# A change to a kernel

A Trainium2 kernel in Tile. Each change is traced through the code before it is run; then its result is given, and at the end why.

## The inputs

From the reference program:

~~~python
D_MODEL = 1024
BATCH = 1
SEQ = 256
DEPTH = 2
CTX_LEN = 256
GRID_W = 64
MLA_HEADS = 8
MLA_NOPE = 64
MLA_ROPE = 32
MLA_V = 64
MLA_QK = MLA_NOPE + MLA_ROPE
Q_LORA = 768
KV_LORA = 256
NA_HEADS = 8
NA_DIM = 64
NA_KH = 8
NA_KW = 16
D_FF = 4 * D_MODEL
N_BRANCH = 2
ROPE_BASE = 10000.0
ROPE_PAIRS = MLA_ROPE // 4
EPS = 1e-6
Q_BLOCK = 128
OFF_CQ = N_BRANCH * D_MODEL
OFF_CKV = OFF_CQ + Q_LORA
OFF_KR = OFF_CKV + KV_LORA
OFF_NA = OFF_KR + MLA_ROPE
IN_COLS = OFF_NA + 3 * NA_HEADS * NA_DIM
N_MEM = 256
GROUP_WIDTH = 512
D_MIX = 4 * GROUP_WIDTH
NORM_EPS = 1e-6
RET_HEADS = 4
RET_HEAD_DIM = 128
RET_CHUNK = 128
SSD_HEADS = 8
SSD_HEAD_DIM = 64
SSD_GROUPS = 2
SSD_STATE = 128
SSD_CONV = 4
SSD_CHUNK = 128
SSD_BC = SSD_GROUPS * SSD_STATE
SSD_CONV_DIM = GROUP_WIDTH + 2 * SSD_BC
SSD_NORM_GROUP = GROUP_WIDTH // SSD_GROUPS
DT_MIN = 1e-3
DT_MAX = 1e-1
A_INIT_MIN = 1.0
A_INIT_MAX = 16.0
SB_HEADS = 4
SB_HEAD_DIM = 128
SB_BLOCK = 128
MEM_HEADS = 4
MEM_HEAD_DIM = 128
def setup_inputs(seed=0):
    out = dict(first_inputs(seed))
    for name, value in second_inputs(seed + 1).items():
        if name != "x":
            out[name + "_2"] = value
    return out
def setup_inputs(seed=0):
    import zlib
    import numpy as np
    out = dict(_drawn_inputs(seed))
    spreads = {}
    factors = {'g_qa': 8.0,
     'g_mla_q': 8.0,
     'g_mla_k': 8.0,
     'g_na_q': 8.0,
     'g_na_k': 8.0,
     'rpb': 8.0,
     'pre_norm_g_2': 2.781,
     'post_norm_g_2': 4.782,
     'conv_b_2': 4.294,
     'd_skip_2': 200.0,
     'ssd_norm_g_2': 18.338,
     'mem_norm_g_2': 8.0}
    for name, (base, spread) in spreads.items():
        noise = np.random.default_rng([zlib.crc32(name.encode()), seed]).standard_normal(out[name].shape)
        drawn = base * np.exp(spread * noise) if base else spread * noise
        out[name] = jnp.asarray(drawn.astype(out[name].dtype))
    for name, factor in factors.items():
        out[name] = (out[name] * factor).astype(out[name].dtype)
    return out
~~~

## The kernel

This version passes the check below. Parts that the changes do not touch are left out, as marked.

~~~python
import numpy as np
import concourse.bass as bass
import concourse.tile as tile
from concourse import bacc as _bacc
from concourse import mybir
from concourse.bass_utils import run_bass_kernel_spmd
F32 = mybir.dt.float32
F32R = mybir.dt.float32r
I32 = mybir.dt.int32
AF = mybir.ActivationFunctionType
ALU = mybir.AluOpType
AX = mybir.AxisListType
PSUM = bass.MemoryType.PSUM
P = 128
EPS = 1e-6
WMAX = 1088
PC1 = 140
PC2 = 88
RSQRT_SEED = 0x5F3759DF
NEG = -1.0e30
LEAD = ((2600, 4000), (3000, 4000), (2600, 4000), (3000, 4000))
MLA_NS = (300, 420)
NA_NS = (310, 285)
class Body:
    def __init__(self, tc, a):
        self.tc, self.nc, self.a = tc, tc.nc, a
        self.n = 0
        self.fill = []
        self.bg = []
        self.credit = 0
        self.early = None
    def tl(self, pool, shape, dt, tag, bufs=None):
        self.n += 1
        kw = {} if bufs is None else {"bufs": bufs}
        return pool.tile(list(shape), dt, tag=tag, name=f"{tag}_{self.n}", **kw)
    def psum(self, tag, bufs):
        return self.tl(self.pp, [P, 512], F32, tag, bufs)
    def acc(self):
        return self.psum("acc", 3)
    def tp(self):
        return self.psum("tp", 3)
    def sc(self):
        return self.psum("s", 2)
    def mm(self, out, lhsT, rhs, start=True, stop=True):
        self.nc.tensor.matmul(out, lhsT, rhs, start=start, stop=stop)
    def mm3(self, out, a, b, start, stop):
        self.mm(out, a[0], b[1], start, False)
        self.mm(out, a[1], b[0], False, False)
        self.mm(out, a[0], b[0], False, stop)
    def tt(self, out, a, b, op):
        self.nc.vector.tensor_tensor(out, a, b, op)
    def stt(self, out, a, s, b, op0, op1):
        self.nc.vector.scalar_tensor_tensor(out, a, s, b, op0, op1)
    def ts(self, out, a, s1, s2, op0, op1=None):
        if op1 is None:
            self.nc.vector.tensor_scalar(out, a, s1, None, op0)
        else:
            self.nc.vector.tensor_scalar(out, a, s1, s2, op0, op1)
    def act(self, out, a, f, **kw):
        self.nc.scalar.activation(out, a, f, **kw)
    def copy(self, out, a):
        self.act(out, a, AF.Copy)
    def split(self, hi, lo, src):
        self.act(hi, src, AF.Copy)
        self.tt(lo, src, hi, ALU.subtract)
    def scaled(self, hi, lo, x, g):
        self.act(hi, x, AF.Identity, scale=g)
        self.stt(lo, x, g, hi, ALU.mult, ALU.subtract)
    def pair(self, pool, tag, t, bufs=None, parts=P):
        if t == 512:
            return (
                self.tl(pool, [P, 512], F32R, tag, bufs)[:parts],
                self.tl(pool, [P, 512], F32R, tag, bufs)[:parts],
            )
        x = self.tl(pool, [P, 512], F32R, tag, bufs)
        return x[:parts, 0:t], x[:parts, t : 2 * t]
    def load_w(self, src, n):
        raw = self.tl(self.wp, [P, WMAX], F32, "raw", 3)
        self.nc.sync.dma_start(raw[:, :n], src)
        hi = self.tl(self.wp, [P, WMAX], F32R, "whi", 3)
        lo = self.tl(self.wp, [P, WMAX], F32R, "wlo", 3)
        self.split(hi[:, :n], lo[:, :n], raw[:, :n])
        return hi, lo
    def hook(self, n=1):
        for _ in range(n):
            if self.fill:
                self.fill.pop(0)()
    def step(self, ns):
        self.credit += ns
        while self.credit > 0 and self.bg:
            d = next(self.bg[0], None)
            if d is None:
                self.bg.pop(0)
            else:
                self.credit -= d
    def flush(self):
        self.step(1.0e9)
        self.credit = 0
    def run(self, gen):
        for _ in gen:
            pass
    def later(self, f, *args):
        yield from f(*args)
    def weave(self, threads, depth, ns):
        threads, active = list(threads), []
        while threads or active:
            if threads and len(active) < depth:
                active.append(threads.pop(0))
            for th in list(active):
                if next(th, True):
                    active.remove(th)
                self.step(ns)
    def gemm_s(self, *args, **kw):
        self.run(self.gen_s(*args, **kw))
    def gemm_a(self, *args, **kw):
        self.run(self.gen_a(*args, **kw))
    def gen_s(self, src, kts, xs, t, evac, fill=0, m=1):
        w = self.load_w(src, len(kts) * P * m)
        w = [x[:, : len(kts) * P * m].rearrange("p (k c) -> p k c", k=len(kts)) for x in w]
        for o in range(m):
            acc = self.acc()[:, :t]
            for i, k in enumerate(kts):
                self.mm3(
                    acc,
                    (w[0][:, i, o * P : (o + 1) * P], w[1][:, i, o * P : (o + 1) * P]),
                    xs[k],
                    i == 0,
                    i == len(kts) - 1,
                )
                if i < len(kts) - 1:
                    yield 1.25 * t
            evac(o, acc)
            yield 1.25 * t
        self.hook(fill)
    def lockstep(self, evacs, kts, xs, t):
        ws, accs = [], []
        for w in self.ready:
            ws.append([x[:, : len(kts) * P].rearrange("p (k c) -> p k c", k=len(kts)) for x in w])
            accs.append(self.acc()[:, :t])
        for i, k in enumerate(kts):
            for w, acc in zip(ws, accs):
                self.mm3(acc, (w[0][:, i, :], w[1][:, i, :]), xs[k], i == 0, i == len(kts) - 1)
        for evac, acc in zip(evacs, accs):
            evac(0, acc)
    def gen_a(self, srcs, kpc, cols, xs, tiles, evac, fill=0, lock=False):
        ws = []
        for s in srcs:
            w = self.load_w(s, kpc * cols)
            ws.append([x[:, : kpc * cols].rearrange("p (k c) -> p k c", k=kpc) for x in w])
        last = len(srcs) * kpc - 1
        for i in range(0, len(tiles), 2):
            grp = tiles[i : i + 2]
            accs = [self.acc()[:, :cols] for _ in grp]
            for c, w in enumerate(ws):
                order = [(t, acc, k) for t, acc in zip(grp, accs) for k in range(kpc)]
                if lock:
                    order.sort(key=lambda x: x[2])
                for t, acc, k in order:
                    kk = c * kpc + k
                    xa = (xs[kk][0][:, t[0] : t[0] + P], xs[kk][1][:, t[0] : t[0] + P])
                    self.mm3(acc, xa, (w[0][:, k, :], w[1][:, k, :]), kk == 0, kk == last)
                    if kk == last:
                        evac(t[1], acc)
                    yield 1.25 * cols
        self.hook(fill)
    def rsqrt(self, src, shape, mul, add):
        nc, pool = self.nc, self.sp
        n = int(np.prod(shape[1:]))
        def t(dt=F32):
            x = self.tl(pool, [P, 32], dt, "rs", 10)[:, :n]
            return x.rearrange("p (a b) -> p a b", a=shape[1]) if len(shape) == 3 else x
        v, y, q, w = t(), t(), t(), t()
        self.ts(v, src, mul, add, ALU.mult, ALU.add)
# ... lines 174 to 179 left out
        self.tt(q, y, y, ALU.mult)
        self.stt(q, q, -0.5, v, ALU.mult, ALU.mult)
        self.stt(y, q, 1.5, y, ALU.add, ALU.mult)
        return y
    def tok_sum(self, s, t):
        ps = self.tp()
        for i in range(t // P):
            self.mm(ps[:, i : i + 1], s[:, i * P : (i + 1) * P], self.ones[:, 0:1])
        return ps[:, : t // P]
    def spread(self, y, nt):
        dg = self.tl(self.sp, [P, 512], F32, "tmp", 3)[:, : nt * P]
        self.tt(
            dg.rearrange("p (a b) -> p a b", a=nt),
            self.ident.unsqueeze(1).to_broadcast([P, nt, P]),
            y.unsqueeze(2).to_broadcast([P, nt, P]),
            ALU.mult,
        )
        ps = self.tp()[:, : nt * P]
        self.mm(ps, self.ones, dg)
        return ps
    def squares(self, xs, t):
        s = None
        for i, x in enumerate(xs):
            q = self.tl(self.sp, [P, 512], F32, "sq", 2)[:, :t]
            if i % 2 == 0 or i == len(xs) - 1:
                self.act(q, x, AF.Square)
            else:
                self.nc.gpsimd.tensor_tensor(q, x, x, ALU.mult)
            if s is None:
                s = q
            else:
                self.tt(s, s, q, ALU.add)
        return s
    def rms(self, xs, t, dim, lead=(0, 0), keep=None):
        s = self.squares(xs, t)
        self.step(lead[0])
        y = self.rsqrt(self.tok_sum(s, t), [P, t // P], 1.0 / dim, EPS)
        self.step(lead[1])
        r = self.spread(y, t // P)
        if keep:
            rb = self.tl(keep, [P, 512], F32, "rsb", 1)[:, :t]
            self.act(rb, r, AF.Copy)
            return rb
        self.flush()
        return r
    def raise_(self, dst, x, k, groups, new):
        hi, lo = new()
        for c0, c1, sa, _ in groups:
            self.scaled(hi[:, c0:c1], lo[:, c0:c1], x[:, c0:c1], sa[:, k : k + 1])
        dst.append((hi, lo))
    def ahead(self, srcs, xg, t, shift, out):
        ws = []
        for src in srcs:
            w = self.load_w(src, 1024)
            ws.append([x[:, :1024].rearrange("p (k c) -> p k c", k=8) for x in w])
        sh = self.tl(self.sp, [P, 8, 4], F32R, "shr", 1)
        pair = shift.rearrange("p r k -> p k r")
        self.split(sh[:, :, 0:2], sh[:, :, 2:4], pair)
        b = self.tl(self.sp, [P, 2, 2], F32, "bsh", 2)
        ps = self.tp()
        for i, w in enumerate(ws):
            for j in range(16):
                self.mm(ps[:, 4 * i : 4 * i + 4], w[j % 2][:, j // 2, :], sh[:, j // 2, :], j == 0, j == 15)
        ps = ps[:, 0:8].rearrange("p (a h b) -> p a h b", a=2, h=2)
        self.copy(b, ps[:, :, 0, :])
        self.tt(b, ps[:, :, 1, :], b, ALU.add)
        accs = [self.acc()[:, :t] for _ in srcs]
        for k in range(8):
            for w, acc in zip(ws, accs):
                self.mm3(acc, (w[0][:, k, :], w[1][:, k, :]), xg[k], k == 0, k == 7)
                yield 1.25 * t
        out.append((accs, b))
    def norm_mod(self, xs, t, groups, r, new=None):
        out = []
        for k, x in enumerate(xs):
            hi, lo = new() if new else self.pair(self.hp, "h", t, 16)
            u = self.tl(self.sp, [P, 512], F32, "tmp", 3)[:, :t]
            for c0, c1, sa, sb in groups:
                c = slice(c0, c1)
                self.stt(u[:, c], x[:, c], sa[:, k : k + 1], r[:, c], ALU.mult, ALU.mult)
                if sb is None:
                    self.split(hi[:, c], lo[:, c], u[:, c])
                else:
                    b = sb[:, k : k + 1]
                    self.act(hi[:, c], u[:, c], AF.Identity, bias=b)
                    self.stt(lo[:, c], u[:, c], b, hi[:, c], ALU.add, ALU.subtract)
            out.append((hi, lo))
        return out
    def softmax(self, s, nk, scale):
        nc = self.nc
        st = self.tl(self.sp, [P, 4], F32, "st", 8)
        nc.vector.tensor_reduce(st[:, 0:1], s[:, :nk], axis=AX.X, op=ALU.max, negate=True)
        b = st[:, 0:1]
        if not isinstance(scale, float) or scale != 1.0:
            self.ts(st[:, 3:4], b, scale, None, ALU.mult)
            b = st[:, 3:4]
        p = self.tl(self.sp, [P, 512], F32, "p", 3)[:, :nk]
        self.act(p, s[:, :nk], AF.Exp, bias=b, scale=scale, accum_out=st[:, 1:2])
        nc.vector.reciprocal(st[:, 2:3], st[:, 1:2])
        self.ts(p, p, st[:, 2:3], None, ALU.mult)
        return p
    def turn(self, p, nk, dst):
        tp = self.tp()[:, :nk]
        for j in range(nk // P):
            self.nc.tensor.transpose(tp[:, j * P : (j + 1) * P], p[:, j * P : (j + 1) * P], self.ident)
        self.copy(dst, tp.rearrange("p (a b) -> p a b", a=nk // P))
    def ada_chunk(self, l, m, kt):
        if self.early is not None:
            raw = self.tl(self.early, [P, 1024], F32, "early", 8)
        else:
            raw = self.tl(self.wp, [P, WMAX], F32, "raw", 3)
        self.nc.sync.dma_start(raw[:, :1024], self.a["w_ada"][l, m, kt])
        if kt == 0:
            self.ada_acc = self.acc()
        acc = self.ada_acc
        for g in range(4):
            self.mm(
# ... lines 297 to 302 left out
        if kt == 7:
            e = self.tl(self.sp, [P, 512], F32, "tmp", 3)[:, :256]
            self.nc.vector.tensor_copy(e, acc[:, :256])
            tp = self.tp()[:, :256]
            for b in range(2):
                self.nc.tensor.transpose(tp[:, b * P : (b + 1) * P], e[:, b * P : (b + 1) * P], self.ident)
            bias = self.col1(l, 16 + 8 * m, 8).rearrange("p (g b) -> p b g", b=2)
            for r in range(2):
                self.tt(
                    self.mods[l][:, m, r, :].rearrange("p (g b) -> p b g", b=2),
                    tp.rearrange("p (b g q) -> p b g q", b=2, g=4)[:, :, :, r],
                    bias,
                    ALU.add,
                )
    def col1(self, l, o, n):
        return self.pcol[:, l * PC1 + o : l * PC1 + o + n]
    def col2(self, l, o, n):
        b = 2 * PC1 + l * PC2 + o
        return self.pcol[:, b : b + n]
    def build(self):
        tc, nc, a = self.tc, self.nc, self.a
        with (
            tc.tile_pool(name="cp", bufs=1) as cp,
            tc.tile_pool(name="wp", bufs=3) as wp,
            tc.tile_pool(name="hp", bufs=16) as hp,
            tc.tile_pool(name="sp", bufs=2) as sp,
            tc.tile_pool(name="pp", bufs=2, space=PSUM) as pp,
            tc.tile_pool(name="dp", bufs=1, space=bass.MemoryType.DRAM) as dp,
        ):
            self.cp, self.wp, self.hp, self.sp, self.pp, self.dp = cp, wp, hp, sp, pp, dp
            kc = self.tl(cp, [P, a["kc1"].shape[1]], F32, "kc")
            nc.sync.dma_start(kc, a["kc1"])
# ... lines 335 to 340 left out
            self.sil = self.tl(cp, [P, 8, 32], F32, "sil")
            nc.vector.memset(self.sil, 0.0)
            th = self.tl(cp, [P, 8, 2], F32, "cth")
            self.act(th, cc, AF.Tanh, scale=0.5)
            self.stt(th, th, 1.0, cc, ALU.add, ALU.mult)
            self.ts(self.sil[:, :, 0:2], th, 0.5, None, ALU.mult)
            self.mods = [self.tl(cp, [P, 6, 2, 8], F32, f"mod{l}") for l in range(2)]
            self.memd = self.tl(dp, [P, 3072], F32, "memd")
            order = [(0, m, k) for m in (1, 0, 2, 4, 3, 5) for k in range(8)]
            order += [(1, m, k) for m in (1, 0, 2, 4, 3, 5) for k in range(8)]
            self.fill = [lambda o=o: self.ada_chunk(*o) for o in order]
            self.mem_y = None
            with tc.tile_pool(name="s0", bufs=1) as s0:
# ... lines 354 to 358 left out
                rr = self.tl(s0, [P, 512], F32, "r0")
                nc.vector.tensor_copy(rr, self.rms(xs, 512, 1024))
                self.hook(16)
                self.early = None
                self.norm1(0, xs, rr)
            self.attention(0)
            with tc.tile_pool(name="xp", bufs=1) as xp:
# ... lines 366 to 371 left out
                with tc.tile_pool(name="mk", bufs=1) as mk:
# ... lines 373 to 375 left out
                    self.hybrid(1, mkv)
    def memory_h(self, l, new, pairs):
        xs = new()
        for k in range(8):
# ... lines 380 to 393 left out
    def memory_k(self, l, h, kv):
        for o in range(4):
            yield from self.gen_s(
                self.a["w_memk"][l, o], range(8), h, 256,
                lambda _, acc, o=o: self.tt(kv[:, o * 256 : o * 256 + 256], acc, self.mem_r, ALU.mult),
            )
    def memory_v(self, l, h, kv):
        for g in range(2):
            def ev(t, acc, g=g):
                c = t * 512 + g * 256
                self.act(kv[:, c : c + 256], acc, AF.Identity, scale=self.mem_y[:, t : t + 1])
            yield from self.gen_a(
                [self.a["w_memv"][l, g, i] for i in range(2)], 4, 256, h, [(0, 0), (P, 1)], ev,
            )
    def norm1(self, l, xs, r):
        self.ready = [self.load_w(self.a["w_s1"][l, 6 + o], 1024) for o in range(2)]
        self.h = self.norm_mod(xs, 512, self.groups1(l), r)
    def groups1(self, l):
        mods = self.mods[l]
        ga = self.tl(self.sp, [P, 2, 8], F32, "ga", 2)
        for i in range(2):
            self.stt(ga[:, i, :], mods[:, 1, i, :], 1.0, self.col1(l, 0, 8), ALU.add, ALU.mult)
        return [(0, 256, ga[:, 1, :], mods[:, 0, 1, :]), (256, 512, ga[:, 0, :], mods[:, 0, 0, :])]
    def attention(self, l):
        tc, nc, a = self.tc, self.nc, self.a
        last = l == 1
        tq = 256 if last else 512
        q0 = 512 - tq
        qts = [2, 3] if last else [0, 1, 2, 3]
        with tc.tile_pool(name=f"at{l}", bufs=2) as ap:
            self.ap = ap
            self.na_bufs = 14 if last else 20
            kr = self.tl(ap, [P, 4, 32], F32, "kr", 1)
            na = {}
            def na_group(g):
                which = ("k", "q", "v")[g // 2]
                c0 = (g % 2) * 256
                tls = [(t * P, t) for t in (qts if which == "q" else range(4))]
                if g % 2 == 0:
                    for _, t in tls:
                        na[which, t] = self.tl(ap, [P, 512], F32, "A", self.na_bufs)
                def ev(t, acc):
                    self.copy(na[which, t][:, c0 : c0 + 256], acc[:, :256])
                    if g < 2:
                        self.copy(kr[:, t, 16 * g : 16 * g + 16], acc[:, 256:272])
                if g < 2:
                    srcs, cols = [a["w_kr"][l, g, i] for i in range(2)], 272
                else:
                    srcs, cols = [a["w_na"][l, g - 2, i] for i in range(2)], 256
                return self.gen_a(srcs, 4, cols, h, tls, ev)
            with tc.tile_pool(name=f"p1{l}", bufs=1) as p1:
                h = self.h
                hq = [(u[:, q0:], v[:, q0:]) for u, v in h]
                def lowrank(base, n, hx, t, gcol, lock=False):
                    raws, state = [], {}
                    def ev(_, acc):
                        r = self.tl(p1, [P, 512], F32, "p1", 8)[:, :t]
                        self.act(r, acc, AF.Copy)
                        q = self.tl(self.sp, [P, 512], F32, "sq", 2)[:, :t]
                        self.act(q, acc, AF.Square)
                        if "s" in state:
                            self.tt(state["s"], state["s"], q, ALU.add)
                        else:
                            state["s"] = q
                        raws.append(r)
                    m = 2 if lock else 0
                    if m:
                        self.lockstep([ev] * 2, range(8), hx, t)
                    for o in range(m, n):
                        self.gemm_s(a["w_s1"][l, base + o], range(8), hx, t, ev)
                    def finish():
                        y = self.rsqrt(self.tok_sum(state["s"], t), [P, t // P], 1.0 / (n * P), EPS)
                        rb = self.spread(y, t // P)
                        out = []
                        for k in range(n):
                            hi, lo = self.pair(ap, "A", t, self.na_bufs)
                            u = self.tl(self.sp, [P, 512], F32, "tmp", 3)[:, :t]
                            self.stt(u, raws[k], self.col1(l, gcol + k, 1), rb, ALU.mult, ALU.mult)
                            self.split(hi, lo, u)
                            out.append((hi, lo))
                        return out
# ... lines 475 to 481 left out
            y = [None] * 4
            with tc.tile_pool(name=f"ml{l}", bufs=1) as mp:
                q = self.tl(mp, [P, len(qts), 768], F32, "q")
                k = self.tl(mp, [P, 4, 768], F32, "k")
                v = self.tl(mp, [P, 4, 512], F32, "v")
                rq = self.mla_proj(l, q, k, v, kr, cq, ckv, qts, q0)
                g = self.tl(self.sp, [P, 1], F32, "gqk", 2)
                self.stt(g, self.col1(l, 72, 1), 96**-0.5, self.col1(l, 73, 1), ALU.mult, ALU.mult)
                self.bg = [self.later(na_group, i) for i in (2, 3, 4, 5)]
                threads = []
                for hp in range(4):
                    def prep(hp=hp):
                        out = []
                        for j in range(2):
                            c = slice((2 * hp + j) * 96, (2 * hp + j) * 96 + 96)
                            out.append(
                                self.qk_t(
                                    96, {t: q[:, t - qts[0], c] for t in qts},
                                    [k[:, t, c] for t in range(4)], g, qts,
                                )
                            )
                        return out, None
                    threads += self.attend(
                        y, hp, prep, [0, 0], 96, qts,
                        lambda t, j, hp=hp: v[:, t, (2 * hp + j) * 64 : (2 * hp + j) * 64 + 64],
                        lambda i, j, hp=hp: rq[:, i * 8 + 2 * hp + j : i * 8 + 2 * hp + j + 1],
                    )
                self.weave(threads, 4, MLA_NS[l])
                self.flush()
            with tc.tile_pool(name=f"th{l}", bufs=1) as thp:
                def gate(o, dst):
                    t = self.tl(thp, [P, tq], F32, "th", 16)
                    dst.append(t)
                    def ev(_, acc):
                        self.act(t, acc, AF.Tanh, scale=0.5)
                    return self.gen_s(a["w_s1"][l, o], range(8), hq, tq, ev, fill=1)
                th1, th2 = [], []
                for o in range(8):
                    self.run(gate(8 + o, th1))
                def ev1(o, acc, c=0):
                    t = th1[c * 2 + o]
                    self.stt(t, t, 1.0, acc, ALU.add, ALU.mult)
                for c in range(4):
                    self.gemm_s(
                        a["w_mla_o"][l, c], range(4), y, tq,
                        lambda o, acc, c=c: ev1(o, acc, c), m=2,
                    )
                self.na_prep(l, na, qts)
                g = self.tl(self.sp, [P, 1], F32, "gqk", 2)
                self.tt(g, self.col1(l, 74, 1), self.col1(l, 75, 1), ALU.mult)
                yn = [None] * 4
                self.bg = [self.later(gate, 16 + o, th2) for o in range(8)]
                threads = []
                for hp in range(4):
                    def prep(hp=hp):
                        c = slice(hp * P, hp * P + P)
                        qk = self.qk_t(
                            P, [na["q", t][:, c] if t in qts else None for t in range(4)],
                            [na["k", t][:, c] for t in range(4)], g, qts,
                        )
                        bias = []
                        for j in range(2):
                            b = self.tl(ap, [P, 2, 256], F32, "bias", 2)
                            nc.sync.dma_start(b, a["rpb"][l, 2 * hp + j])
                            bias.append(b)
                        return [qk, qk], bias
                    threads += self.attend(
                        yn, hp, prep, [0, 64], 64, qts,
                        lambda t, j, hp=hp: na["v", t][:, hp * P + j * 64 : hp * P + j * 64 + 64],
                    )
                self.weave(threads, 4, NA_NS[l])
                self.flush()
                m = []
                def ev2(o, acc, c=0):
                    i = c * 2 + o
                    self.stt(th2[i], th2[i], 1.0, acc, ALU.add, ALU.mult)
                    self.tt(th2[i], th2[i], th1[i], ALU.add)
                    hi, lo = self.pair(self.hp, "h", tq, 16)
                    self.split(hi, lo, th2[i])
                    m.append((hi, lo))
                for c in range(4):
                    self.gemm_s(
                        a["w_na_o"][l, c], range(4), yn, tq,
                        lambda o, acc, c=c: ev2(o, acc, c), m=2,
                    )
                self.m = m
    def mla_proj(self, l, q, k, v, kr, cq, ckv, qts, q0):
        nc, a = self.nc, self.a
        sp = self.sp
        for g in range(3):
            self.gemm_a(
                [a["w_uq"][l, g, i] for i in range(2)], 3, 256, cq,
                [(t * P - q0, t) for t in qts],
                lambda t, acc, g=g: self.copy(q[:, t - qts[0], g * 256 : g * 256 + 256], acc),
            )
        def ev(t, acc, c):
            if c == 0:
                self.copy(
                    k[:, t, :].rearrange("p (h d) -> p h d", h=8)[:, :, 0:64],
                    acc.rearrange("p (h d) -> p h d", h=8),
                )
            else:
                self.copy(v[:, t, :], acc)
        for c in range(2):
            self.gemm_a(
                [a["w_ukv"][l, c]], 2, 512, ckv, [(t * P, t) for t in range(4)],
                lambda t, acc, c=c: ev(t, acc, c),
            )
        kh4 = k.rearrange("p t (h d) -> p t h d", h=8)
        qh4 = q.rearrange("p t (h d) -> p t h d", h=8)
        nq = len(qts)
        st = self.tl(self.ap, [P, 2, 32], F32, "st2", 2)
        for i, t in enumerate(qts):
            s1 = self.tl(self.ap, [P, 768], F32, "big", 2)
            self.act(s1, q[:, i, :], AF.Square)
            nc.vector.tensor_reduce(
                st[:, 0, i * 8 : i * 8 + 8], s1.rearrange("p (h d) -> p h d", h=8), axis=AX.X, op=ALU.add
            )
        rq = self.tl(self.ap, [P, 32], F32, "rq", 1)
        nc.vector.tensor_copy(
            rq[:, : nq * 8], self.rsqrt(st[:, 0, : nq * 8], [P, nq * 8], 1.0 / 96, EPS)
        )
        tabs = []
        for o in (76, 108):
            g = self.col1(l, o, 32).rearrange("p (c d) -> p c d", c=2)
            tb = self.tl(self.ap, [P, 2, 2, 2, 16], F32, "ropeg", 2)
            for i in range(2):
                for c in range(2):
                    self.tt(
# ... lines 611 to 621 left out
        self.tt(sk, kr, kr, ALU.mult)
        nc.vector.tensor_reduce(s4, sk, axis=AX.X, op=ALU.add)
        self.rotate(kr[:, 2:4, :].unsqueeze(2), tabs[1], 1)
        self.tt(kr[:, 0:2, :], kr[:, 0:2, :], self.col1(l, 108, 32).unsqueeze(1).to_broadcast([P, 2, 32]), ALU.mult)
        for t in range(4):
            s2 = self.tl(self.ap, [P, 768], F32, "big", 2)[:, 0:512].rearrange("p (h d) -> p h d", h=8)
            self.act(s2, kh4[:, t, :, 0:64], AF.Square)
            nc.vector.tensor_reduce(st[:, 1, t * 8 : t * 8 + 8], s2, axis=AX.X, op=ALU.add)
        kk = st[:, 1, :].rearrange("p (t h) -> p t h", t=4)
        self.tt(kk, kk, s4.unsqueeze(2).to_broadcast([P, 4, 8]), ALU.add)
# ... lines 632 to 642 left out
    def rotate(self, x, tab, n):
        w = []
        for i in range(2):
            u = self.tl(self.sp, [P, 512], F32, "tmp", 3)[:, : n * 64].rearrange(
                "p (t h d) -> p t h d", t=2, h=n
            )
            self.tt(u, x, tab[:, i].unsqueeze(2).to_broadcast([P, 2, n, 32]), ALU.mult)
            w.append(u)
        self.tt(x[:, :, :, 0:16], w[0][:, :, :, 0:16], w[0][:, :, :, 16:32], ALU.subtract)
        self.tt(x[:, :, :, 16:32], w[1][:, :, :, 0:16], w[1][:, :, :, 16:32], ALU.add)
    def na_prep(self, l, na, qts):
        nc, sp = self.nc, self.sp
        for w, tiles in (("q", qts), ("k", range(4))):
            st = self.tl(self.ap, [P, 2, 32], F32, "st2", 2)[:, 0, :]
            n = len(tiles)
            for i, t in enumerate(tiles):
                s = self.tl(self.ap, [P, 768], F32, "big", 2)[:, 0:512]
                self.act(s, na[w, t], AF.Square)
                nc.vector.tensor_reduce(
                    st[:, i * 8 : i * 8 + 8], s.rearrange("p (h d) -> p h d", h=8), axis=AX.X, op=ALU.add
                )
            m, e = (1.0, 64 * EPS) if w == "q" else (1.0 / 64, EPS)
            r = self.rsqrt(st[:, : n * 8], [P, n * 8], m, e)
            for i, t in enumerate(tiles):
                x = na[w, t].rearrange("p (h d) -> p h d", h=8)
                self.tt(x, x, r[:, i * 8 : i * 8 + 8].unsqueeze(2).to_broadcast([P, 8, 64]), ALU.mult)
    def qk_t(self, d, qs, ks, g, qts):
        nc = self.nc
        out = []
        for which, src, tiles in (("q", qs, qts), ("k", ks, range(4))):
            tp = self.tp()
            c0 = tiles[0] * P
            for t in tiles:
                nc.tensor.transpose(tp[:d, t * P : t * P + P], src[t], self.ident)
            hi = self.tl(self.ap, [P, 512], F32R, "qk", 8)
            lo = self.tl(self.ap, [P, 512], F32R, "qk", 8)
            if which == "q":
                self.act(hi[:d, c0:], tp[:d, c0:], AF.Identity, scale=g[:d])
                self.stt(lo[:d, c0:], tp[:d, c0:], g[:d], hi[:d, c0:], ALU.mult, ALU.subtract)
            else:
                self.split(hi[:d], lo[:d], tp[:d])
            out.append((hi, lo))
        return out
    def attend(self, dst, hp, prep, r0, d, qts, vsel, scale=None):
        t = 256 if len(qts) == 2 else 512
        st = {}
        def start():
            st["qk"], st["bias"] = prep()
            dst[hp] = self.pair(self.ap, "A", t, self.na_bufs)
            yield
            yield
        def item(lat, j, i, tok):
            nk = 512 if lat else 256
            if i == 0:
                st[lat, j] = self.tl(self.ap, [P, 4, 256], F32, "pt", 3)
            (qhi, qlo), (khi, klo) = st["qk"][j]
            rows = slice(r0[j], r0[j] + d)
            s = self.sc()
            c = slice(tok * P, tok * P + P)
            self.mm3(s[:, :nk], (qhi[rows, c], qlo[rows, c]), (khi[rows, :nk], klo[rows, :nk]), True, True)
            if lat and st["bias"] is not None:
                self.tt(s[:, 256:512], s[:, 256:512], st["bias"][j][:, i, :], ALU.add)
            p = self.softmax(s, nk, 1.0 if scale is None else scale(qts.index(tok), j))
            yield
            yield
            self.turn(p, nk, st[lat, j][:, 0 : nk // P, i * P : i * P + P])
        def reduce(lat):
            yield
            yield
            n = 4 if lat else 2
            yp = self.tp()[:, 0:256]
            for kt in range(n):
                for j in range(2):
                    self.mm(
                        yp[64 * j : 64 * j + 64], vsel(kt, j), st[lat, j][:, kt, :], kt == 0, kt == n - 1
                    )
            c = slice(t - 256, t) if lat else slice(0, 256)
            hi, lo = dst[hp]
            self.split(hi[:, c], lo[:, c], yp)
        out = [start()]
        for lat in (True, False):
            tiles = [i for i in qts if (i >= 2) == lat]
            if tiles:
                out += [item(lat, j, i, tok) for j in range(2) for i, tok in enumerate(tiles)]
                out.append(reduce(lat))
        return out
    def ffn(self, l, t):
        tc, nc, a = self.tc, self.nc, self.a
        x, m, mods = self.x, self.m, self.mods[l]
        t0 = 512 - t
        groups = [(256 - t0, 512 - t0, 0)] + ([(0, 256, 1)] if t == 512 else [])
        xs = [x[:, k, t0:] for k in range(8)]
        gt = self.tl(self.sp, [P, 2, 8], F32, "ga", 2)
        self.ts(gt, mods[:, 2, :, :], 0.5, None, ALU.mult)
        with tc.tile_pool(name=f"ff{l}", bufs=1) as fp:
            def mem_tiles():
                z = self.tl(fp, [P, 8, 256], F32, "memT")
                return [z[:, k, :] for k in range(8)]
            mh = self.memory_h(l, mem_tiles, lambda: self.pair(fp, "memh", 256, 8))
            kv = self.tl(fp, [P, 1024], F32, "kv")
            ga = self.tl(self.sp, [P, 2, 8], F32, "ga", 2)
            for r in range(2):
                self.stt(ga[:, r, :], mods[:, 4, r, :], 1.0, self.col1(l, 8, 8), ALU.add, ALU.mult)
            gm = [(c0, c1, ga[:, r, :], mods[:, 3, r, :]) for c0, c1, r in groups]
            xg = []
            for o in range(8):
                def ev(_, acc, o=o):
                    for c0, c1, r in groups:
                        c = slice(c0, c1)
                        self.stt(xs[o][:, c], acc[:, c], gt[:, r, o : o + 1], xs[o][:, c], ALU.mult, ALU.add)
                    self.raise_(xg, xs[o], o, gm, lambda: self.pair(fp, "hid", t, 32))
                self.gemm_s(a["w_out"][l, o], range(8), m, t, ev, fill=1)
            first = []
            self.bg = [self.ahead([a["w_ff1"][l, o] for o in range(2)], xg, t, mods[:, 3, :, :], first)]
            self.bg += [self.memory_k(l, mh, kv)]
            rb = self.rms(xs, t, 1024, LEAD[2 * l], fp)
            self.flush()
            hid = []
            def square(u):
                nc.gpsimd.tensor_tensor(u, u, u, ALU.mult)
                hi, lo = self.pair(fp, "hid", t, 32)
                self.split(hi, lo, u)
                hid.append((hi, lo))
            accs, b = first[0]
            for i, acc in enumerate(accs):
                u = self.tl(self.sp, [P, 512], F32, "tmp", 3)[:, :t]
                self.tt(u, acc, rb, ALU.mult)
                for c0, c1, r in groups:
                    self.act(u[:, c0:c1], u[:, c0:c1], AF.Relu, bias=b[:, i, r : r + 1])
                square(u)
            self.ready = [self.load_w(a["w_ff1"][l, o], 1024) for o in (2, 3)]
            h = self.norm_mod(xs, t, gm, rb)
            nc.sync.dma_start(self.memd[:, 2048 * l : 2048 * l + 1024], kv)
            nh = 2 if t == 512 else 1
            per = 32 // nh
            for hf in range(nh):
                if hf:
                    hid = []
                def ev(_, acc):
                    u = self.tl(self.sp, [P, 512], F32, "tmp", 3)[:, :t]
                    self.act(u, acc, AF.Relu)
                    square(u)
                if hf == 0:
                    self.lockstep([ev] * 2, range(8), h, t)
                for o in range(0 if hf else 4, per):
                    self.gemm_s(a["w_ff1"][l, hf * per + o], range(8), h, t, ev, fill=1)
                for o in range(8):
                    acc = self.acc()[:, :t]
                    for kg in range(per // 8):
                        w = self.load_w(a["w_ff2"][l, o, hf * (per // 8) + kg], 1024)
                        w = [z[:, :1024].rearrange("p (k c) -> p k c", k=8) for z in w]
                        for k in range(8):
                            kk = kg * 8 + k
                            self.mm3(acc, (w[0][:, k, :], w[1][:, k, :]), hid[kk], kk == 0, kk == per - 1)
                        self.hook(1)
                    for c0, c1, r in groups:
                        c = slice(c0, c1)
                        self.stt(
                            xs[o][:, c], acc[:, c], mods[:, 5, r, o : o + 1], xs[o][:, c], ALU.mult, ALU.add
                        )
            if l == 0:
                kv = self.tl(fp, [P, 1024], F32, "kv")
                self.bg = [self.memory_v(0, mh, kv)]
                rb = self.rms(xs, t, 1024, LEAD[1])
                nc.sync.dma_start(self.memd[:, 1024:2048], kv)
                self.norm1(1, xs, rb)
    def hybrid(self, l, mkvs):
        tc, nc, a = self.tc, self.nc, self.a
        sp = self.sp
        xs = [self.x[:, k, 256:512] for k in range(8)]
        with tc.tile_pool(name=f"hy{l}", bufs=1) as yp:
            self.yp = yp
            kc = self.tl(yp, [P, a["kc2"].shape[1]], F32, "kc2")
            nc.sync.dma_start(kc, a["kc2"])
# ... lines 817 to 821 left out
            pg = self.col2(l, 0, 8)
            hx = self.hx if l else [self.pre(0, k) for k in range(8)]
            ry = self.rsqrt(self.tok_sum(self.squares(xs, 256), 256), [P, 2], 1.0 / 1024, EPS)
            tk = self.tl(yp, [P, 2], F32, "tk")
            nc.vector.tensor_copy(tk, ry)
            h = self.norm_mod(xs, 256, [(0, 256, pg, None)], self.spread(ry, 2))
            ys = [None] * 16
            def new():
                return self.f1()
            def proj(o, ev):
                return self.gen_s(a["w_s2"][l, o], range(8), h, 256, lambda _, acc: ev(acc))
            def plain(o, dst):
                t = new()
                dst.append(t)
                return proj(o, lambda acc: self.act(t, acc, AF.Copy))
            def gate(o, dst):
                t = new()
                dst.append(t)
                def ev(acc):
                    u = self.tl(self.yp, [P, 256], F32, "hg", 2)
                    self.act(u, acc, AF.Tanh, scale=0.5)
                    self.stt(t, u, 1.0, acc, ALU.add, ALU.mult)
                return proj(o, ev)
            def out(i, src):
                hi, lo = self.pair(self.hp, "h", 256, 16)
                self.split(hi, lo, src)
                ys[i] = (hi, lo)
            rv = self.tl(yp, [P, 2, 512], F32, "rv")
# ... lines 850 to 852 left out
            def ev0(t, acc):
                y = tk[:, t : t + 1]
                self.act(rv[:, t, 0:256], acc[:, 0:256], AF.Identity, scale=y)
                self.act(dt[:, t, :], acc[:, 256:264], AF.Identity, scale=y)
            self.gemm_a([a["w_dt"][l, i] for i in range(2)], 4, 264, hx, toks, ev0, lock=True)
            def vgroup(i, dst, c0):
                return self.gen_a(
                    [a["w_v2"][l, i, j] for j in range(2)], 4, 256, hx, toks,
                    lambda t, acc: self.act(
                        dst[:, t, c0 : c0 + 256], acc, AF.Identity, scale=tk[:, t : t + 1]
                    ),
                )
# ... lines 865 to 867 left out
            def conv(o):
                s = xc[o] = new()
                def ev(acc):
                    b = self.tl(yp, [P, 260], F32, "pad", 2)
                    nc.gpsimd.memset(b[:, 0:3], 0.0)
                    self.act(b[:, 3:259], acc, AF.Copy)
                    c = self.tl(self.yp, [P, 256], F32, "hg", 2)
                    self.act(c, acc, AF.Identity, bias=cb[:, o : o + 1], scale=cw[:, 24 + o : 25 + o])
                    for kk in range(3):
                        self.stt(
# ... lines 878 to 893 left out
            delta, da = self.ssd_delta(l, dt)
            def spin(o, dst):
                t = new()
                dst.append(t)
                def ev(acc):
                    sw = self.tl(self.yp, [P, 256], F32, "hg", 2)
                    self.act(sw[0:64], acc[64:128], AF.Copy)
                    self.act(sw[64:128], acc[0:64], AF.Copy)
                    self.tt(t, acc, self.rcos, ALU.mult)
                    nc.gpsimd.tensor_tensor(sw, sw, self.rsin, ALU.mult)
                    nc.gpsimd.tensor_tensor(t, t, sw, ALU.add)
                return proj(o, ev)
            def bank(f, o, n, dst):
                return [self.later(f, o + i, dst) for i in range(n)]
            self.bg = bank(spin, 12, 4, rq) + bank(spin, 16, 4, rk) + bank(gate, 20, 4, rg)
# ... lines 909 to 917 left out
            def half(o):
                t = new()
                tot.append(t)
                return self.gen_s(
                    a["w_out2"][l, 0, o], range(8), ys, 256, lambda _, acc: self.act(t, acc, AF.Copy)
                )
# ... lines 924 to 951 left out
                def ev(_, acc, o=o):
                    self.tt(tot[o], acc, tot[o], ALU.add)
# ... lines 954 to 966 left out
    def pre(self, l, k):
        hi, lo = self.pair(self.hp, "h", 256, 16)
        self.scaled(hi, lo, self.x[:, k, 256:512], self.col2(l, k, 1))
        return hi, lo
    def f1(self):
        return self.tl(self.yp, [P, 256], F32, "f", 29)
    def ssd_delta(self, l, dt):
        sp = self.sp
        pr = self.col2(l, 72, 16)
        def t():
            return self.tl(self.yp, [P, 2, 8], F32, "dl", 12)
# ... lines 978 to 999 left out
    def ssd(self, l, xc, half, da, zg, out):
        nc, yp, sp = self.nc, self.yp, self.sp
# ... lines 1002 to 1021 left out
        us = []
        def pair(p):
            ws = []
            for j in range(2):
                hd = 2 * p + j
                st = self.tl(yp, [P, 3, 128], F32, "seg", 2)
                self.ts(st[:, 0, :], self.strict, da[:, 0, hd : hd + 1], None, ALU.mult)
                self.ts(st[:, 1, :], self.strict, da[:, 1, hd : hd + 1], None, ALU.mult)
                self.ts(st[:, 2, :], self.ones, da[:, 1, hd : hd + 1], None, ALU.mult)
                s = self.sc()
                self.mm(s[:, 0:256], st[:, 0, :], self.tri1, True, False)
                self.mm(s[:, 128:256], st[:, 2, :], self.tri1[:, 0:128], False, True)
                self.mm(s[:, 256:384], st[:, 1, :], self.tri1[:, 0:128])
                w = self.tl(yp, [P, 384], F32, "w384", 6)
                self.act(w, s[:, 0:384], AF.Exp)
                nc.gpsimd.tensor_tensor(w, w, cbs[hd // 4], ALU.mult)
                ws.append(w)
            yield
            y = self.tp()[:, 0:256]
            for j in range(2):
                hd = 2 * p + j
                c = slice(hd * 64, hd * 64 + 64)
                self.mm(y[64 * j : 64 * j + 64], xdt[0][:, c], ws[j][:, 0:256], True, False)
                self.mm(y[64 * j : 64 * j + 64, 128:256], xdt[1][:, c], ws[j][:, 256:384], False, True)
            u = self.f1()
            d = self.col2(l, 68, 4)
            dh = self.tl(sp, [P, 1], F32, "dh", 2)
            self.ts(dh, d[:, p : p + 1], 0.5, None, ALU.mult)
            self.stt(u, xc[p], dh, y, ALU.mult, ALU.add)
            self.tt(u, u, zg[p], ALU.mult)
            us.append(u)
# ... lines 1053 to 1069 left out
    def retention(self, rq, rk, rv, rg, out):
# ... lines 1071 to 1101 left out
        for p in range(2):
            rb = self.spread(r[:, 4 * p : 4 * p + 4], 4)
            for j in range(2):
# ... lines 1105 to 1107 left out
                out(hd, us[hd])
    def stick(self, bq, bk, sv, bg, out):
        nc, yp, sp = self.nc, self.yp, self.sp
        sc = P**-0.5
# ... lines 1112 to 1121 left out
        self.act(e, e, AF.Ln, bias=1.0)
        mask = self.bmask.unsqueeze(1).to_broadcast([P, 2, 128])
        def diag(x, hd):
            return x[:, hd, :].rearrange("p (b c) -> p b c", b=3)[:, 0:3:2, :]
# ... lines 1126 to 1147 left out
def _s(w, kts=8, cols=P):
    l, k, c = w.shape
    w = w.reshape(l, k // (kts * P), kts, P, c // cols, cols)
    return np.ascontiguousarray(w.transpose(0, 4, 1, 3, 2, 5)).reshape(
        l, c // cols, k // (kts * P), P, kts * cols
    )
def _colmaj(v):
    return v.reshape(-1, P).T
def _t(x):
    return np.ascontiguousarray(x.T.reshape(8, P, -1).transpose(1, 0, 2))
def _layout(i):
    f = lambda n: np.asarray(i[n])
    L = 2
# ... lines 1161 to 1196 left out
        b.reshape(L, 8, 2, P, 256).transpose(0, 1, 3, 2, 4).astype(np.float32, copy=False)
# ... lines 1198 to 1262 left out
def kernel(**inputs):
    d = _layout(inputs)
    nc = _bacc.Bacc("TRN2", target_bir_lowering=False, num_devices=1)
    aps = {k: nc.dram_tensor(k, v.shape, F32, kind="ExternalInput").ap() for k, v in d.items()}
    aps["out"] = nc.dram_tensor("out", (P, 8, 256), F32, kind="ExternalOutput").ap()
    with tile.TileContext(nc) as tc:
        Body(tc, aps).build()
    r = run_bass_kernel_spmd(nc, [d], core_ids=[0])
    y = np.asarray(r.results[0]["out"])
    return np.ascontiguousarray(y.transpose(1, 0, 2).reshape(1024, 256).T)[None]
~~~

## The check

Each version is built for the chip and then run in the instruction-level simulator with its race detector on. The run must end, and the outputs must be finite and agree with the reference within bounds. A version can fail by a data race, a semaphore race, a deadlock, NaN or inf, wrong values, a read of memory that it has not written, or a refusal by the build. The simulator fills memory that was never written with NaN and refuses most reads of bytes that still belong to an earlier tile. Tile gives a tile its slot at its first write; tiles of one tag take their slots in the order in which the code first writes them, while other ready work may be reordered; a deadlock over slots is found when the kernel is built.

## Change 1, to the kernel above

~~~diff
--- before.py
+++ after.py
@@ -222,33 +222,42 @@
             return rb
         self.flush()
         return r
-    def raise_(self, dst, x, k, groups, new):
-        hi, lo = new()
+    def lift(self, dst, x, k, groups, shift, new):
+        part = []
         for c0, c1, sa, _ in groups:
-            self.scaled(hi[:, c0:c1], lo[:, c0:c1], x[:, c0:c1], sa[:, k : k + 1])
-        dst.append((hi, lo))
-    def ahead(self, srcs, xg, t, shift, out):
+            hi, lo = new(), new()
+            n = c1 - c0
+            self.scaled(hi[:, 0:n], lo[:, 0:n], x[:, c0:c1], sa[:, k : k + 1])
+            if not part:
+                self.split(hi[:, n : n + 2], lo[:, n : n + 2], shift[:, :, k])
+            part.append((hi, lo))
+        dst.append(part)
+    def ahead(self, srcs, xg, groups, out):
         ws = []
         for src in srcs:
             w = self.load_w(src, 1024)
             ws.append([x[:, :1024].rearrange("p (k c) -> p k c", k=8) for x in w])
-        sh = self.tl(self.sp, [P, 8, 4], F32R, "shr", 1)
-        pair = shift.rearrange("p r k -> p k r")
-        self.split(sh[:, :, 0:2], sh[:, :, 2:4], pair)
-        b = self.tl(self.sp, [P, 2, 2], F32, "bsh", 2)
-        ps = self.tp()
-        for i, w in enumerate(ws):
-            for j in range(16):
-                self.mm(ps[:, 4 * i : 4 * i + 4], w[j % 2][:, j // 2, :], sh[:, j // 2, :], j == 0, j == 15)
-        ps = ps[:, 0:8].rearrange("p (a h b) -> p a h b", a=2, h=2)
-        self.copy(b, ps[:, :, 0, :])
-        self.tt(b, ps[:, :, 1, :], b, ALU.add)
-        accs = [self.acc()[:, :t] for _ in srcs]
+        accs = [[self.sc() if i else self.acc() for i in range(len(groups))] for _ in srcs]
         for k in range(8):
             for w, acc in zip(ws, accs):
-                self.mm3(acc, (w[0][:, k, :], w[1][:, k, :]), xg[k], k == 0, k == 7)
-                yield 1.25 * t
-        out.append((accs, b))
+                for i, (hi, lo) in enumerate(xg[k]):
+                    n = 256 if i else 258
+                    self.mm3(
+                        acc[i][:, 0:n], (w[0][:, k, :], w[1][:, k, :]), (hi[:, 0:n], lo[:, 0:n]), k == 0, k == 7
+                    )
+                    yield 320
+        for acc in accs:
+            b = self.tl(self.sp, [P, 2], F32, "bsh", 4)
+            self.nc.vector.tensor_copy(b, acc[0][:, 256:258])
+            out.append((acc, b))
+    def settle(self, first, groups, rb, new, f):
+        for acc, b in first:
+            u = new()
+            for i, (c0, c1, _, _) in enumerate(groups):
+                r = 1 if c0 == 0 and len(groups) == 2 else 0
+                self.tt(u[:, c0:c1], acc[i][:, 0:256], rb[:, c0:c1], ALU.mult)
+                self.act(u[:, c0:c1], u[:, c0:c1], f, bias=b[:, r : r + 1])
+            yield u
     def norm_mod(self, xs, t, groups, r, new=None):
         out = []
         for k, x in enumerate(xs):
@@ -524,7 +533,7 @@
                 for c in range(4):
                     self.gemm_s(
                         a["w_mla_o"][l, c], range(4), y, tq,
-                        lambda o, acc, c=c: ev1(o, acc, c), m=2,
+                        lambda o, acc, c=c: ev1(o, acc, c), m=2, fill=1,
                     )
                 self.na_prep(l, na, qts)
                 g = self.tl(self.sp, [P, 1], F32, "gqk", 2)
@@ -562,7 +571,7 @@
                 for c in range(4):
                     self.gemm_s(
                         a["w_na_o"][l, c], range(4), yn, tq,
-                        lambda o, acc, c=c: ev2(o, acc, c), m=2,
+                        lambda o, acc, c=c: ev2(o, acc, c), m=2, fill=1,
                     )
                 self.m = m
     def mla_proj(self, l, q, k, v, kr, cq, ckv, qts, q0):
@@ -750,10 +759,12 @@
                     for c0, c1, r in groups:
                         c = slice(c0, c1)
                         self.stt(xs[o][:, c], acc[:, c], gt[:, r, o : o + 1], xs[o][:, c], ALU.mult, ALU.add)
-                    self.raise_(xg, xs[o], o, gm, lambda: self.pair(fp, "hid", t, 32))
+                    self.lift(
+                        xg, xs[o], o, gm, mods[:, 3, :, :], lambda: self.tl(fp, [P, 512], F32R, "hid", 32)
+                    )
                 self.gemm_s(a["w_out"][l, o], range(8), m, t, ev, fill=1)
             first = []
-            self.bg = [self.ahead([a["w_ff1"][l, o] for o in range(2)], xg, t, mods[:, 3, :, :], first)]
+            self.bg = [self.ahead([a["w_ff1"][l, o] for o in range(2)], xg, gm, first)]
             self.bg += [self.memory_k(l, mh, kv)]
             rb = self.rms(xs, t, 1024, LEAD[2 * l], fp)
             self.flush()
@@ -763,12 +774,9 @@
                 hi, lo = self.pair(fp, "hid", t, 32)
                 self.split(hi, lo, u)
                 hid.append((hi, lo))
-            accs, b = first[0]
-            for i, acc in enumerate(accs):
-                u = self.tl(self.sp, [P, 512], F32, "tmp", 3)[:, :t]
-                self.tt(u, acc, rb, ALU.mult)
-                for c0, c1, r in groups:
-                    self.act(u[:, c0:c1], u[:, c0:c1], AF.Relu, bias=b[:, i, r : r + 1])
+            for u in self.settle(
+                first, gm, rb, lambda: self.tl(self.sp, [P, 512], F32, "tmp", 3)[:, :t], AF.Relu
+            ):
                 square(u)
             self.ready = [self.load_w(a["w_ff1"][l, o], 1024) for o in (2, 3)]
             h = self.norm_mod(xs, t, gm, rb)
~~~

### Trace

**Step 1. The diff in order.**
- `raise_` becomes `lift`. Each column group now gets its own hi and lo tile (tag "hid", F32R), and the first group also receives two shift columns at 256:258.
- `ahead` drops the "shr" tile, the "tp" bank and the 2-column matmuls. It takes one PSUM tile per source and group, from "acc" for group 0 and "s" for group 1. "bsh" becomes [P,2] with 4 bufs.
- `settle` is new. It scales by `rb`, adds the bias and applies Relu into "tmp".
- `w_mla_o` and `w_na_o` gain `fill=1`, which adds four hooks each and so touches `ada_chunk`, its "acc" tile and `mods`.
- `ffn` passes `mods[:, 3, :, :]` to `lift`, `gm` to `ahead`, and consumes `first` through `settle`.

**Step 2. Is the shift ready when `lift` reads it?**
Formerly `mods[:, 3]` was read inside `ahead`, after all eight `w_out` hooks. Now `lift` runs in the evac of `w_out` o=0, and `gen_s` calls `evac(o, acc)` before `self.hook(fill)`. The read therefore moves eight hooks earlier.

The order is `(1, 0, 2, 4, 3, 5)` with eight chunks each. In the printed lines `hook(16)` does m=1 and 0, and the gates th1 and th2 (`fill=1`, 8+8) do m=2 and 4. The added 4+4 hooks do m=3, chunk 7 running in the last `w_na_o` hook. `ffn` starts after that, so the write of `mods[l][:, m, r, :]` at `kt == 7` precedes the read in program order and Tile makes the dependency.

Hooks in unseen lines do not alter the argument: whatever count N stood before the old read stands before the new one, N−8+8. The added hooks close this.

**Step 3. Does an open ada accumulator starve "acc" (3 banks)?**
`ada_acc` is taken at kt 0 and kept until kt 7. After `w_mla_o`, chunks 0..3 are done and one bank stays open through `na_prep` and the start of the weave. The background gates each need one "acc" at a time: two of three. Gates 0..3 finish chunks 4..7, gates 4..7 open the next one, and `w_na_o` finishes it. `w_na_o` also uses its accumulators one at a time.

The two-bank `gen_a` of `na_group` belongs to the earlier weave, flushed before th1. At `ahead`, 16+24+8 = 48 chunks have run, a multiple of eight, so no ada bank is open. Old count: 40, the same residue. `ahead` takes two "acc" and `memory_k` cycles the third, with no fill. No cycle.

**Step 4. Chunk 7 now falls mid-weave (gate 3). Could its "tp" or "tmp" tile block?**
In `turn`, `reduce` and `qk_t`, each "tp" tile is filled and evacuated between yields, so no thread keeps one across a yield. The "tmp" tile `e` is consumed by the transposes at once. Its "raw" tile rotates through `wp` while the gate's weights are already split. Nothing waits on a later instruction.

**Step 5. Slots of "hid".**
Layer 0 has t=512 and groups (256,512,0),(0,256,1). Chunk 0 takes slots 0..3, chunk 4 slots 16..19, chunk 7 slots 28..31: exactly 32 of 32. The next first write is in `square`, tile 33. It needs a free slot, and the last readers of chunk 0's tiles are `ahead`'s k=0 matmuls, all issued by the explicit `self.flush()` before `settle`. So the release does not depend on anything after the waiter.

With t=256 there is one group (0,256,0) and 16 tiles. Tile size stays [P,512], so the pool does not grow.

**Step 6. Are all bytes of a moving operand written?**
Group 0: `scaled` writes 0:256 of both tiles, and `split` writes `hi[:, n : n + 2]`, 256:258, from `shift[:, :, k]`, shape [P,2]. `ahead` reads `n = 256 if i else 258`. Group 1 reads 0:256 only. Columns 258:512 stay unwritten and unread. Both tiles are F32R, as the previous matmul operands were; 258 fp32 columns occupy 1032 bytes, within the 2 KiB bank.

**Step 7. PSUM banks in `ahead`.**
Four tiles at t=512: acc, s, acc, s. The printed s users (`attend`, later `ssd`) are not live here; `rms` uses "tp" for `tok_sum` and `spread`. Banks total 3+3+2 = 8, as before.

The Trainium skill says that a first matmul clears the written bits of its whole bank on the quadrants written, so two open groups that both start in one bank and on the same quadrant would spoil each other. Here every accumulation group has its own tile, and `mm3` sets start only on the first product at k=0 and stop on the last at k=7. Main columns and shift columns are one matmul output, hence one group.

**Step 8. The bias and `settle`.**
Column 256 accumulates W·shift for r=0 and 257 for r=1; `tensor_copy(b, acc[0][:, 256:258])` follows the last matmul. `flush` drives the generator to its end, so `first` holds two entries.

At t=512, i=0: c0=256 gives r=0, with `acc[0][:, 0:256]` times `rb[:, 256:512]`. At i=1: c0=0, r=1, `acc[1]`. At t=256: c0=0 but length 1, so r=0. These match the r values of `groups`. Both halves of `u` are written before `square(u)`.

The multiply has one PSUM input and `rb` in SBUF; VectorE may take one from PSUM. `tensor_copy` reads PSUM from VectorE into SBUF, also legal. ScalarE takes `b[:, r : r + 1]` as a per-partition bias.

**Step 9. Arithmetic and removed code.**
relu(r·W(x·ga) + W·shift) equals the former formula, with the same three split products. Dropping the hi·hi/lo pairing of the old bias loop loses only lo·lo. The removed "shr", "tp" and `copy` carried only Tile's own dependencies. "bsh" with four bufs receives two tiles per layer, and they live until `settle`.

**Step 10. Other users and space.**
No printed line still calls `raise_` or the old `ahead`; parts of `hybrid`, `memory_h` and `build` are not printed and are not guessed. "bsh" and "shr" shrink. Yields total 8·2·2·320 = 10240, as before with 8·2·640, so the pacing holds.

**Step 11. Weighing.**
The riskiest new access is the early read of `mods[:, 3]` in `lift`; the eight hooks from `m=2, fill=1` on the two output projections close it, and the multiple of eight keeps the ada bank shut at `ahead`. No fault was found; the forecast is a pass.

Verdict before the run: it passes the check (chance of passing: 90 in 100).

### Result

The version passed the check.

## Why change 1 passed

A near version read memory that it had not written, or went out of bounds:

~~~text
RuntimeError: Attempt to read data for sbuf tensor mod0_6_84 (id: 11) accessed memory that's uninitialized
~~~

From that version to this one:

~~~diff
--- before.py
+++ after.py
@@ -534,5 +534,5 @@
                     self.gemm_s(
                         a["w_mla_o"][l, c], range(4), y, tq,
-                        lambda o, acc, c=c: ev1(o, acc, c), m=2,
+                        lambda o, acc, c=c: ev1(o, acc, c), m=2, fill=1,
                     )
                 self.na_prep(l, na, qts)
@@ -572,5 +572,5 @@
                     self.gemm_s(
                         a["w_na_o"][l, c], range(4), yn, tq,
-                        lambda o, acc, c=c: ev2(o, acc, c), m=2,
+                        lambda o, acc, c=c: ev2(o, acc, c), m=2, fill=1,
                     )
                 self.m = m
~~~

`lift` runs inside the evac of `w_out`, and `gen_s` calls `evac(o, acc)` before `self.hook(fill)`. The first read of `shift[:, :, k]`, which is `mods[:, 3]`, therefore moved ahead of the eight `w_out` hooks. In the kernel before, `ahead` read it after all eight.

The fill order for layer 0 is `(1, 0, 2, 4, 3, 5)`, eight chunks each, and `mods` is written only at `kt == 7`. Counted over the printed hooks, `hook(16)` plus 16 gates gives 32 chunks at the start of `ffn`: m=1, 0, 2 and 4, with m=3 untouched. The two `fill=1` arguments add 4+4, so 40 chunks are done and m=3 is complete before `lift` reads it.

The near version differs only in lacking those two arguments. Its message names `mod0_6_84`, the layer 0 modulation tile, as read while uninitialized. That agrees with 32 chunks; the message does not name the reading instruction, so `lift`'s `split` is the likely one. Tile orders a read after writes already traced, and cannot supply a write that the program issues later.

The new hooks also leave 48 chunks at `ahead`, a multiple of eight, so no ada accumulator occupies one of the three "acc" banks.

On a chip. No chip run of this version is shown, and a pass in the simulator leaves that open.

The trace in hindsight. The forecast was right. Step 2 decided it: it found the read moved before eight hooks and the eight added hooks that restore the count. One statement in it is false: "The added 4+4 hooks do m=3". Those in `w_mla_o` do chunks 0..3 of m=4; the th2 gates finish m=4 and do chunks 0..3 of m=3; those in `w_na_o` do chunks 4..7 of m=3. Step 3 counts this correctly, and the total of 40 before `ffn` stands. Step 1 is also wrong on the dropped matmuls: they have four columns, `ps[:, 4 * i : 4 * i + 4]`, not two. Step 10 is wrong that "bsh" shrinks: two slots of 16 bytes and four of 8 are both 32 bytes per partition before padding, and "shr" is removed, not shrunk. The result settles the doubts over "acc" banks and "hid" slots for the build and the simulator. Hooks in left-out lines were set aside, not counted.

To carry over. When a read moves from after a loop into an evac of that loop, count the deferred producer chunks run by then; the hook of the same iteration comes after the evac.
